# A change to a kernel

A Trainium2 kernel in Tile. Each change is traced through the code before it is run; then its result is given, and at the end why.

## The inputs

From the reference program:

~~~python
D_MODEL = 1024
BATCH = 1
SEQ = 256
DEPTH = 2
CTX_LEN = 256
GRID_W = 64
N_MIXERS = 2
ADA_CHUNKS = 6
NORM_EPS = 1e-6
HG_HEADS = 8
HG_DK = D_MODEL // HG_HEADS
HG_DV = D_MODEL // HG_HEADS
HG_CHUNK = 32
MLA_HEADS = 16
MLA_Q_LORA = 256
MLA_KV_LORA = 128
MLA_NOPE = 64
MLA_ROPE = 32
MLA_V = 64
MLA_QK = MLA_NOPE + MLA_ROPE
ROPE_THETA = 10000.0
Q_BLOCK = 128
MOE_GROUPS = 4
MOE_EXPERTS_PER_GROUP = 8
MOE_EXPERTS = MOE_GROUPS * MOE_EXPERTS_PER_GROUP
MOE_TOP_K = 2
MOE_FF = 512
MOE_BLOCK = 256
kernel_name = 'hybrid_hgrn2_mla_hmoe_dit'
_drawn_inputs = setup_inputs
def setup_inputs(seed: int = 0) -> dict:
    key = jax.random.key(seed)
    ks = jax.random.split(key, 25)
    n_hg = (DEPTH + 1) // 2
    n_mla = DEPTH // 2
    D = D_MODEL
    def nrm(k, shape, scale):
        return scale * jax.random.normal(k, shape, jnp.float32)
    return {
        'x': nrm(ks[0], (BATCH, SEQ, D), 1.0),
        'c': nrm(ks[1], (BATCH, D), 1.0),
        'ctx': nrm(ks[2], (BATCH, CTX_LEN, D), 1.0),
        'c_ctx': nrm(ks[3], (D,), 1.0),
        'ada_w': nrm(ks[4], (DEPTH, D, ADA_CHUNKS * D), 0.5 * D ** -0.5),
        'ada_b': nrm(ks[5], (DEPTH, ADA_CHUNKS * D), 0.02),
        'norm_mix_g': 1.0 + nrm(ks[6], (DEPTH, D), 0.02),
        'norm_ffn_g': 1.0 + nrm(ks[7], (DEPTH, D), 0.02),
        'hg_w_in': nrm(ks[8], (n_hg, D, 5 * D), D ** -0.5),
        'hg_lower_bounds': nrm(ks[9], (2, DEPTH + 1, D), 0.1),
        'hg_out_norm_g': 1.0 + nrm(ks[10], (n_hg, HG_DV), 0.02),
        'hg_w_out': nrm(ks[11], (n_hg, D, D), D ** -0.5),
        'mla_w_in': nrm(ks[12], (n_mla, D, MLA_Q_LORA + MLA_KV_LORA + MLA_ROPE), D ** -0.5),
        'mla_q_norm_g': 1.0 + nrm(ks[13], (n_mla, MLA_Q_LORA), 0.02),
        'mla_kv_norm_g': 1.0 + nrm(ks[14], (n_mla, MLA_KV_LORA), 0.02),
        'mla_w_qb': nrm(ks[15], (n_mla, MLA_Q_LORA, MLA_HEADS * MLA_QK), MLA_Q_LORA ** -0.5),
        'mla_w_kvb': nrm(ks[16], (n_mla, MLA_KV_LORA, MLA_HEADS * (MLA_NOPE + MLA_V)), MLA_KV_LORA ** -0.5),
        'mla_q_qknorm_g': 1.0 + nrm(ks[17], (n_mla, MLA_QK), 0.02),
        'mla_k_qknorm_g': 1.0 + nrm(ks[18], (n_mla, MLA_QK), 0.02),
        'mla_w_out': nrm(ks[19], (n_mla, MLA_HEADS * MLA_V, D), (MLA_HEADS * MLA_V) ** -0.5),
        'moe_w_group': nrm(ks[20], (DEPTH, D, MOE_GROUPS), D ** -0.5),
        'moe_w_expert': nrm(ks[21], (DEPTH, D, MOE_EXPERTS), D ** -0.5),
        'moe_w_gate': nrm(ks[22], (DEPTH, MOE_EXPERTS, D, MOE_FF), D ** -0.5),
        'moe_w_up': nrm(ks[23], (DEPTH, MOE_EXPERTS, D, MOE_FF), D ** -0.5),
        'moe_w_down': nrm(ks[24], (DEPTH, MOE_EXPERTS, MOE_FF, D), MOE_FF ** -0.5),
    }
def setup_inputs(seed=0):
    import zlib
    import numpy as np
    out = dict(_drawn_inputs(seed))
    spreads = {}
    factors = {'ctx': 2.773,
     'norm_mix_g': 6.807,
     'norm_ffn_g': 3.434,
     'hg_lower_bounds': 8.0,
     'hg_out_norm_g': 7.33,
     'mla_q_norm_g': 8.0,
     'mla_kv_norm_g': 8.0,
     'mla_q_qknorm_g': 8.0,
     'mla_k_qknorm_g': 8.0}
    for name, (base, spread) in spreads.items():
        noise = np.random.default_rng([zlib.crc32(name.encode()), seed]).standard_normal(out[name].shape)
        drawn = base * np.exp(spread * noise) if base else spread * noise
        out[name] = jnp.asarray(drawn.astype(out[name].dtype))
    for name, factor in factors.items():
        out[name] = (out[name] * factor).astype(out[name].dtype)
    return out
~~~

## The kernel

This version passes the check below. Parts that the changes do not touch are left out, as marked.

~~~python
from contextlib import ExitStack
import numpy as np
import concourse.bass as bass
import concourse.tile as tile
from concourse import mybir
from concourse.masks import make_identity
F32 = mybir.dt.float32
F32R = mybir.dt.float32r
F16 = mybir.dt.float16
BF16 = mybir.dt.bfloat16
I32 = mybir.dt.int32
U8 = mybir.dt.uint8
# ... lines 13 to 16 left out
DRAM = bass.MemoryType.DRAM
EPS = 1e-6
TABLE = "natural_log_exp_and_others"
D = 1024
T = 512
NH = 8
E = 32
CAP = 64
SM_SCALE = float(96 ** -0.5)
def prepare(inputs):
    a = {k: np.asarray(v) for k, v in inputs.items()}
    f = np.float32
    o = {}
    o["xall"] = np.concatenate([a["ctx"][0], a["x"][0]], axis=0)
    cc = np.stack([a["c"][0], a["c_ctx"]], axis=-1)
    o["cc"] = cc.reshape(8, 128, 2).transpose(1, 0, 2).reshape(128, 16)
    o["ada_w"] = a["ada_w"].reshape(2, 8, 128, 3, 2048).transpose(0, 3, 1, 2, 4).copy()
    o["ada_w"][0, 0] = a["ada_w"][0, :, 0:2048].reshape(8, 128, 2, 8, 128).transpose(3, 1, 0, 2, 4).reshape(8, 128, 2048)
    ab = np.zeros((2, 3, 4, 32, 512), f)
    ab[:, :, :, 0, :] = a["ada_b"].reshape(2, 3, 4, 512)
    ab[:, :, :, 1, :] = a["ada_b"].reshape(2, 3, 4, 512)
    o["ada_b"] = ab.reshape(2, 3, 128, 512)
    gf = np.zeros((2, 2, 32, 512), f)
    gf[:, :, 0, :] = a["norm_ffn_g"].reshape(2, 2, 512)
    gf[:, :, 1, :] = a["norm_ffn_g"].reshape(2, 2, 512)
    o["gffn"] = gf.reshape(2, 64, 512)
    cols = [a["norm_mix_g"].reshape(2, 8, 128).transpose(2, 0, 1).reshape(128, 16),
            a["hg_lower_bounds"].reshape(2, 3, 8, 128).transpose(3, 0, 1, 2).reshape(128, 48),
            a["hg_out_norm_g"].reshape(128, 1),
            a["mla_q_norm_g"].reshape(2, 128).T,
            a["mla_kv_norm_g"].reshape(128, 1),
            a["ada_b"][0, 0:2048].reshape(16, 128).T]
    o["cols"] = np.concatenate(cols, axis=1)
    w = a["hg_w_in"][0].reshape(8, 128, 5, 8, 128)
    wh = w[:, :, [1, 2, 0, 4]]
    o["hg_w"] = wh.transpose(3, 1, 2, 0, 4).reshape(8, 128, 4096)
    wv = a["hg_w_in"][0].reshape(8, 128, 5, 2, 512)[:, :, 3]
    o["hg_wv"] = wv.transpose(2, 1, 0, 3).reshape(2, 128, 4096)
    o["hg_wo"] = a["hg_w_out"][0].reshape(2, 4, 128, 1024).transpose(0, 2, 1, 3).reshape(2, 128, 4096)
    o["mla_wi"] = a["mla_w_in"][0].reshape(8, 128, 416).transpose(1, 0, 2)
    o["mla_wq"] = a["mla_w_qb"][0].reshape(2, 128, 1536).transpose(1, 0, 2)
    o["mla_wkv"] = a["mla_w_kvb"][0]
    o["mla_wo"] = a["mla_w_out"][0].reshape(2, 4, 128, 1024).transpose(0, 2, 1, 3).reshape(2, 128, 4096)
    o["qkg"] = np.concatenate([a["mla_q_qknorm_g"], a["mla_k_qknorm_g"]], axis=1)
    rows = np.repeat(np.arange(4), 64)
    colp = np.tile(np.arange(64), 4)
    inv = (f(10000.0) ** (-np.arange(0, 16, 2, dtype=f) / f(16))).astype(f)
    ang = np.stack([rows, colp], axis=-1).astype(f)[..., None] * inv
    cs = np.stack([np.cos(ang), np.sin(ang)], axis=0).astype(f).reshape(2, 2, 128, 1, 16)
    o["cs"] = np.repeat(cs, 4, axis=3).transpose(2, 0, 1, 3, 4).reshape(128, 256)
    rw = np.concatenate([a["moe_w_group"], a["moe_w_expert"]], axis=2)
# ... lines 68 to 74 stand in the diff
        self.ctx, self.tc, self.nc, self.I, self.out = ctx, tc, tc.nc, I, out
        self.dbg = dbg or {}
        self.slots = []
    def dump(self, name, ap):
        if name in self.dbg:
            self.nc.gpsimd.dma_start(self.dbg[name], ap)
    def setup(self):
        tc, nc, ctx, I = self.tc, self.nc, self.ctx, self.I
        nc.scalar.preload_act_table_set(TABLE)
        self.cp = cp = ctx.enter_context(tc.tile_pool(name="const", bufs=1))
        self.dp = ctx.enter_context(tc.tile_pool(name="dscr", bufs=1, space=DRAM))
        self.sp = ctx.enter_context(tc.tile_pool(name="small", bufs=2))
        self.ident = cp.tile([128, 128], F32, tag="ident", name="ident")
        make_identity(nc, self.ident)
        self.cols = cp.tile([128, 84], F32, tag="cols", name="cols")
        nc.scalar.dma_start(self.cols, I["cols"])
        nc.vector.tensor_scalar(self.cols[:, 76:84], self.cols[:, 76:84], 1.0, None, op0=ALU.add)
        self.cc = cp.tile([128, 16], F32, tag="cc", name="cc")
        nc.scalar.dma_start(self.cc, I["cc"])
        self.eps = cp.tile([128, 1], F32, tag="eps", name="eps")
        nc.vector.memset(self.eps, EPS)
        cS = self.cS = cp.tile([128, 8, 32], F32, tag="cS", name="cS")
        nc.vector.memset(cS, 0.0)
        sg = self.sp.tile([128, 16], F32, tag="sg16", name="sg16")
        self.sigmoid(sg, self.cc, -1)
        nc.vector.tensor_tensor(cS[:, :, 0:2], self.cc.rearrange("p (k v) -> p k v", v=2),
                                sg.rearrange("p (k v) -> p k v", v=2), op=ALU.mult)
        self.colA = [cp.tile([128, 8, 2], F32, tag=f"colA{l}", name=f"colA{l}") for l in range(2)]
        self.colB = [cp.tile([128, 8, 2], F32, tag=f"colB{l}", name=f"colB{l}") for l in range(2)]
        self.colAf = [cp.tile([128, 8, 2], F32, tag=f"colAf{l}", name=f"colAf{l}") for l in range(2)]
        self.colBf = [cp.tile([128, 8, 2], F32, tag=f"colBf{l}", name=f"colBf{l}") for l in range(2)]
        self.ada_d = [self.dp.tile([4, 2, 1024], F32, tag=f"adad{l}", name=f"adad{l}") for l in range(2)]
        self.iota = cp.tile([128, 512], F32, tag="iota", name="iota")
        with tc.tile_pool(name="iotap", bufs=1, reuse_waits="tile") as ip:
            iota_i = ip.tile([128, 512], I32, tag="iotai", name="iotai")
            nc.gpsimd.iota(iota_i, pattern=[[1, 512]], base=0, channel_multiplier=0)
            nc.vector.tensor_copy(self.iota, iota_i)
    def pst(self, tag, bufs=1):
        return self.ps.tile([128, 512], F32, tag=tag, name=tag, bufs=bufs)
    def mm(self):
        return self.pst("mm", 4)
    def sm(self):
        self.turn_sm += 1
        return self.pst(self.of_sm[self.turn_sm % len(self.of_sm)])
    def ac(self):
        self.turn_ac += 1
        return self.pst(self.of_ac[self.turn_ac % len(self.of_ac)])
    def banks(self, sm, ac):
        self.of_sm, self.of_ac, self.turn_sm, self.turn_ac = sm, ac, -1, -1
    def add_slots(self, st, name, n, side="left"):
        pool = st.enter_context(self.tc.tile_pool(name=name, bufs=1, side=side, reuse_waits="tile"))
        for _ in range(n):
            tag = f"w{len(self.slots)}"
            self.slots.append(pool.tile([128, 4096], F32, tag=tag, name=tag))
    def set_order(self, order):
        self.order, self.turn = order, 0
    def slot(self, i=None):
        if i is None:
# ... lines 133 to 135 left out
    def rstd(self, ss, n, w, tag):
        V, S = self.nc.vector, self.nc.scalar
# ... lines 138 to 140 left out
        V.tensor_scalar(m, ss, -0.5 / n, -0.5 * EPS, op0=ALU.mult, op1=ALU.add)
# ... lines 142 to 147 left out
        V.scalar_tensor_tensor(r, m, 1.5, r, op0=ALU.add, op1=ALU.mult)
# ... lines 149 to 155 left out
    def ada_first(self, j, ring):
        nc, I = self.nc, self.I
        w = ring.tile([128, 8, 256], F32, tag="aw", name="aw", bufs=4)
        nc.sync.dma_start(w.rearrange("p k n -> p (k n)"), I["ada_w"][0, 0, j])
        ps = self.ac()
# ... lines 161 to 165 left out
        pt = self.sm()
# ... lines 167 to 169 left out
        nc.vector.tensor_reduce(d, pt[:, 0:256].rearrange("p (z a r) -> p z r a", z=2, r=32)[:, :, 0:2, :], axis=AX.X, op=ALU.add)
        B, A = self.colB[0][:, j, :], self.colA[0][:, j, :]
        nc.vector.tensor_scalar(B, d[:, 0, :], self.cols[:, 68 + j:69 + j], None, op0=ALU.add)
        nc.vector.tensor_scalar(A, d[:, 1, :], self.cols[:, 76 + j:77 + j], self.cols[:, j:j + 1], op0=ALU.add, op1=ALU.mult)
    def ada_piece(self, l, g, k, ps, w, tmp):
        nc, I = self.nc, self.I
        nc.sync.dma_start(w, I["ada_w"][l, g, k])
# ... lines 177 to 184 left out
        (nc.scalar if l else nc.sync).dma_start(b, I["ada_b"][l, g])
        nc.vector.tensor_tensor(S, self.ada_ps, b, op=ALU.add)
        if g == 2:
            gf = gf[0:64]
            (nc.scalar if l else nc.sync).dma_start(gf, I["gffn"][l])
            nc.vector.scalar_tensor_tensor(S[0:64], S[0:64], 1.0, gf, op0=ALU.add, op1=ALU.mult)
        pt = self.sm()
# ... lines 192 to 196 left out
        if g == 0:
            col(self.colB[l], 0)
            gm = self.cols[:, l * 8:(l + 1) * 8].rearrange("p (a j) -> p a j", a=2)
            for v in range(2):
                nc.vector.scalar_tensor_tensor(self.colA[l][:, :, v].rearrange("p (a j) -> p a j", a=2), pv[:, 2:4, :, v],
                                               1.0, gm, op0=ALU.add, op1=ALU.mult)
# ... lines 203 to 219 left out
    def split(self, raw, pool, shape, bufs=3):
# ... lines 221 to 223 left out
        L = pool.tile(shape, F32R, tag="wL", name="wL", bufs=bufs)
        nc.vector.tensor_tensor(L, raw, H, op=ALU.subtract)
        return H, L
    def hgrn(self):
        tc, nc, I = self.tc, self.nc, self.I
        PE, V, S, G = nc.tensor, nc.vector, nc.scalar, nc.gpsimd
        with ExitStack() as left, ExitStack() as st:
# ... lines 231 to 237 left out
            def vstep(acc, k, H, L):
                c = slice(k % 2 * 512, k % 2 * 512 + 512)
                for tt in range(4):
                    ts = slice(tt * 128, tt * 128 + 128)
# ... lines 242 to 244 left out
            with tc.tile_pool(name="hin", bufs=1, side="right", reuse_waits="tile") as ip:
                ss = self.sp.tile([128, 4], F32, tag="ss", name="ss")
                xn = []
                for tt in range(4):
                    xi = ip.tile([128, 1024], F32, tag="xin", name="xin", bufs=4)
                    nc.sync.dma_start(xi, I["xall"][tt * 128:(tt + 1) * 128, :])
                    xn.append(xi)
                xT = ip.tile([128, 8, 512], F32, tag="xT", name="xT")
                for tt in range(4):
                    jk = xT[:, tt * 2:tt * 2 + 2, :].rearrange("p a b -> p (a b)")
# ... lines 255 to 257 left out
                def turn(k):
# ... lines 259 to 261 left out
                    (S.copy if k % 2 else V.tensor_copy)(xT[:, k, :], pt)
# ... lines 263 to 265 left out
                for k in range(8):
                    if k % 2 == 0:
                        c = slice(k * 512, k * 512 + 1024)
                        nc.sync.dma_start(raw[:, c], I["hg_wv"][0][:, c])
                    self.ada_first(k, ip)
                    h = ip.tile([128, 512], F32, tag="htmp", name="htmp", bufs=2)
                    for v in range(2):
                        c = slice(256 - 256 * v, 512 - 256 * v)
                        V.tensor_scalar(h[:, c], xT[:, k, c], self.colA[0][:, k, v:v + 1], self.colB[0][:, k, v:v + 1],
                                        op0=ALU.mult, op1=ALU.add)
# ... lines 276 to 280 left out
                for k in range(8):
                    if k % 2 == 0:
                        H, L = self.split(raw[:, k * 512:k * 512 + 1024], wp, [128, 1024])
                    vstep(acc, k, H, L)
            self.dump("hT", hH)
            cw = st.enter_context(tc.tile_pool(name="hgb", bufs=1, side="right", reuse_waits="tile"))
            m32 = cw.tile([128, 128], F32, tag="m32", name="m32")
            masks = []
            for d in range(2):
                sgn = 1 if d == 0 else -1
                nc.vector.memset(m32, 1.0)
                G.affine_select(out=m32, in_=m32, pattern=[[sgn, 128]], compare_op=ALU.is_ge, fill=0.0, base=0,
# ... lines 293 to 295 left out
                masks.append(m)
# ... lines 297 to 300 left out
            for b in scT:
                G.memset(b, 0.0)
# ... lines 303 to 314 left out
            V.tensor_tensor(om, e3[:, :, 1, :], e3[:, :, 2, :], op=ALU.add)
            V.tensor_tensor(mx, om, e3[:, :, 0, :], op=ALU.add)
# ... lines 317 to 325 left out
            def ada_some(n):
                for _ in range(n):
                    self.ada_piece(*ada_todo.pop(0), self.mm, aring.tile([128, 2048], F32, tag="aw", name="aw", bufs=2),
                                   lambda: [hp.tile([128, 512], F32, tag="adx", name=f"ad{t}", bufs=4) for t in "bsg"])
            def vproj(i, V4):
                acc_ = acc
                if i:
                    acc_, raw = [self.mm() for _ in range(4)], self.slot()
                    nc.sync.dma_start(raw, I["hg_wv"][i])
                    for q in range(4):
                        H, L = self.split(raw[:, q * 1024:(q + 1) * 1024], wp, [128, 1024])
# ... lines 337 to 341 left out
            def dir_pre(h, d, z):
# ... lines 343 to 345 left out
                G.memset(g[:, :, 0:1], 0.0)
# ... lines 347 to 349 left out
                V.tensor_tensor_scan(gf, smask.rearrange("p t j -> p (t j)"), gf, 0.0, op0=ALU.mult, op1=ALU.add)
# ... lines 351 to 376 left out
            def core(h, V4, hh, dd, sq, gs, dst):
                vs = slice(hh * 128, hh * 128 + 128)
                Sst, qts, scs = [], [], []
                both = cw.tile([128, 512], F32, tag="on", name="both")
                for d in range(2):
# ... lines 382 to 388 left out
                    qts.append(qt)
# ... lines 390 to 402 left out
                    scs.append(sc)
                    if d:
                        V.tensor_tensor(both, scs[0], sc, op=ALU.add)
                    order = [0, 1, 2, 3] if d == 0 else [1, 0, 3, 2]
                    pk = self.sm()
# ... lines 408 to 412 left out
                    pd = self.sm()
                    for i in range(3):
                        cs = slice(i * 128, i * 128 + 128)
# ... lines 416 to 418 left out
                    for i in range(1, 3):
                        V.scalar_tensor_tensor(ss[:, i, :], ss[:, i - 1, :], x["E"][:, order[i], 6:7], pd[:, i * 128:(i + 1) * 128],
                                               op0=ALU.mult, op1=ALU.add)
                    Sst.append((ss, {order[i + 1]: i for i in range(3)}))
                po = self.ac()
                for tt in range(4):
                    ts = slice(tt * 128, tt * 128 + 128)
                    ops = [(both[:, ts], V4[:, tt, vs])]
                    for d in range(2):
                        ss, pos = Sst[d]
                        if tt in pos:
                            ops.append((qts[d][:, ts], ss[:, pos[tt], :]))
                    for i, (l_, r_) in enumerate(ops):
                        PE.matmul(po[:, ts], l_, r_, start=(i == 0), stop=(i == len(ops) - 1))
                ssq = cw.tile([128, 4], F32, tag="ssq", name="ssq", bufs=2)
                on = cw.tile([128, 4, 128], F32, tag="on", name="on", bufs=1)
                for tt in range(4):
                    ts = slice(tt * 128, tt * 128 + 128)
# ... lines 437 to 440 left out
                pt = self.sm()
# ... lines 442 to 444 left out
            for h in range(8):
# ... lines 446 to 450 left out
                nc.sync.dma_start(raw, I["hg_w"][h])
                for q in range(4):
                    H, L = self.split(raw[:, q * 1024:(q + 1) * 1024], wp, [128, 1024])
                    p = self.mm()
                    for k in range(8):
                        c = slice(k * 128, k * 128 + 128)
# ... lines 457 to 459 left out
                    if q < 2:
                        dd.append(dir_pre(h, q, p))
# ... lines 462 to 472 left out
                def dst():
                    if h < 7:
                        return oT[:, h, :]
                    o7.append(cw.tile([128, 512], F32, tag="on", name="o7"))
# ... lines 477 to 483 left out
            for i in range(2):
                nc.sync.dma_start(wop[i], I["hg_wo"][i])
# ... lines 486 to 489 left out
            for h in range(8):
                o = oT[:, h, :] if h < 7 else o7[0]
                S.copy(oH[:, h, :], o)
                (V if h % 2 else G).tensor_tensor(oL[:, h, :], o, oH[:, h, :], op=ALU.subtract)
            for tt in range(4):
                S.dma_start(x[:, tt, :], I["xall"][tt * 128:(tt + 1) * 128, :])
            acc = [[self.mm(), self.mm()], [self.mm(), self.mm()]]
            parts = {}
            def out_proj(tts, hs, ns=(0, 1)):
                for h in hs:
                    if h not in parts:
                        parts[h] = self.split(wop[h // 4][:, (h % 4) * 1024:(h % 4) * 1024 + 1024], wp, [128, 1024])
                    H, L = parts[h]
                    for tt in tts:
                        ts = slice(tt * 128, tt * 128 + 128)
                        for n in ns:
                            c = slice(n * 512, n * 512 + 512)
# ... lines 507 to 516 left out
            acc += [[self.sm(), self.ac()], scP]
# ... lines 518 to 520 left out
            del parts[4]
# ... lines 522 to 538 left out
    def load_router(self, pool, l):
        self.rw = pool.tile([128, 8, 36], F32, tag="rw", name="rw")
        (self.nc.gpsimd if l else self.nc.sync).dma_start(self.rw, self.I["rw"][l])
    def router(self, pool, l, pb):
        PE, V, rw = self.nc.tensor, self.nc.vector, self.rw
# ... lines 544 to 548 left out
        for v in ([0] if l else [1, 0]):
            o = slice(64 + v * 64, 64 + v * 64 + 36)
# ... lines 551 to 555 left out
    def residual(self, tt, acc, row, n=None):
        nc, x = self.nc, self.x
        for n in range(2) if n is None else (n,):
            ns = slice(n * 512, n * 512 + 512)
            t = self.tmp()
            nc.vector.tensor_tensor(t, acc[n], row[n], op=ALU.mult)
            nc.vector.tensor_tensor(x[:, tt, ns], x[:, tt, ns], t, op=ALU.add)
    def tmp(self):
        return self.mp.tile([128, 512], F32, tag="tmp", name="tmp", bufs=2 if self.l else 3)
    def open_moe(self, l, NT):
        tc, nc = self.tc, self.nc
        PE, V = nc.tensor, nc.vector
# ... lines 568 to 571 left out
        self.mp = mp = st.enter_context(tc.tile_pool(name=f"moe{l}", bufs=1, side="right", reuse_waits="tile"))
# ... lines 573 to 601 left out
    def route_constants(self):
        G = self.nc.gpsimd
        G.tensor_scalar(self.rio, self.iota[:, 0:E], -1.0, float(E), op0=ALU.mult, op1=ALU.add)
        G.memset(self.far, -1e30)
        tri32 = self.tmp()[:, 0:128]
        G.memset(tri32, 1.0)
        G.affine_select(out=tri32, in_=tri32, pattern=[[1, 128]], compare_op=ALU.is_gt, fill=0.0, base=0, channel_multiplier=-1)
        G.tensor_copy(self.tri, tri32)
        G.memset(self.ones, 1.0)
    def turned(self, tt, b, S):
# ... lines 612 to 615 left out
        xT = self.xrT(tt, b)
        (S.copy if S is self.nc.scalar else S.tensor_copy)(xT.rearrange("p k t -> p (k t)"), pt)
        return xT
# ... lines 619 to 622 left out
    def turned_logits(self, lg, xT, b, v):
        for k in range(4):
            self.nc.tensor.matmul(lg[:, 0:36], xT[:, k, :], self.rwA[v][:, b * 4 + k, :], start=(b == 0 and k == 0),
                                  stop=(b == 1 and k == 3))
    def route_tile(self, tt, v):
        V, S = self.nc.vector, self.nc.scalar
# ... lines 629 to 634 left out
        V.scalar_tensor_tensor(self.lo[:, i, :], lg[:, 0:36], r, self.rb[v], op0=ALU.mult, op1=ALU.add)
# ... lines 636 to 640 left out
    def choice(self, tt):
        nc, rp, rio, Cb, V = self.nc, self.rp, self.rio, self.Cb, self.nc.vector
# ... lines 643 to 663 left out
        V.tensor_tensor(el.rearrange("p (g e) -> p g e", g=4), lo[:, 4:36].rearrange("p (g e) -> p g e", g=4),
                        other.rearrange("p (g o) -> p g o", o=1).to_broadcast([128, 4, 8]), op=ALU.add)
        yield
        for c in range(2):
# ... lines 668 to 671 left out
            if c == 0:
                V.scalar_tensor_tensor(el, a, -2e30, el, op0=ALU.mult, op1=ALU.add)
                yield
        V.tensor_tensor(Cb[:, i, :], self.A[0][:, i, :], self.A[1][:, i, :], op=ALU.add)
        yield
    def route_rank(self, tt):
        nc, Cb = self.nc, self.Cb
        PE, V = nc.tensor, nc.vector
# ... lines 680 to 684 left out
        V.scalar_tensor_tensor(self.Rm[:, i, :], pr[:, 0:E], 1.0, Cb[:, i, :], op0=ALU.add, op1=ALU.mult)
    def route_last(self, tt, acc, row):
        nc, x, rp = self.nc, self.x, self.rp
        PE, V, S, G = nc.tensor, nc.vector, nc.scalar, nc.gpsimd
        i = tt if self.NT == 4 else tt - 2
        ET = mybir.EngineType
        with self.tc.manual_schedule(engines={ET.DVE, ET.Activation}):
# ... lines 692 to 696 left out
            xT = [self.turned(tt, 0, V), None]
            S.activation(self.h2L[:, i, :], xt, AF.Square, accum_out=ss)
            xT[1] = self.turned(tt, 1, S)
# ... lines 700 to 703 left out
            for b in range(2):
                self.turned_logits(lg, xT[b], b, 0)
# ... lines 706 to 709 left out
            V.scalar_tensor_tensor(self.lo[:, i, :], lg[:, 0:36], r, self.rb[0], op0=ALU.mult, op1=ALU.add)
# ... lines 711 to 713 left out
    def route_pair(self, a, b, acc, finish):
        nc, x = self.nc, self.x
        V, S = nc.vector, nc.scalar
        ET = mybir.EngineType
        with self.tc.manual_schedule(engines={ET.PE, ET.DVE, ET.Activation}):
            ss = self.rp.tile([128, 2, 2], F32, tag="rs2", name="rs2")
            lg = {}
            def half(tt, n):
                ns = slice(n * 512, n * 512 + 512)
                V.tensor_tensor(x[:, tt, ns], x[:, tt, ns], acc[tt][n], op=ALU.add)
                S.activation(self.h2L[:, tt - a, ns], x[:, tt, ns], AF.Square, accum_out=ss[:, n, tt - a:tt - a + 1])
            finish(a, 0)
            finish(a, 1)
            half(a, 0)
            finish(b, 0)
            half(a, 1)
            x0 = self.turned(a, 0, S)
            finish(b, 1)
# ... lines 732 to 738 left out
            V.tensor_tensor(ss[:, 0, :], ss[:, 0, :], ss[:, 1, :], op=ALU.add)
# ... lines 740 to 745 left out
            for tt in (a, b):
                V.scalar_tensor_tensor(self.lo[:, tt - a, :], lg[tt][:, 0:36], r[tt], self.rb[0], op0=ALU.mult, op1=ALU.add)
# ... lines 748 to 754 left out
    def h2_parts(self, tt, n, v, r, pre=None):
        V, S, G = self.nc.vector, self.nc.scalar, self.nc.gpsimd
        i = tt if self.NT == 4 else tt - 2
        some = lambda t: t.rearrange("p (q m k) -> p m q k", m=2, k=4)[:, n]
# ... lines 759 to 762 left out
        else:
            if not pre:
                V.tensor_tensor(y, xt, some(self.rA[v]), op=ALU.mult)
            V.scalar_tensor_tensor(y, y, r, some(self.rB[v]), op0=ALU.mult, op1=ALU.add)
        yq = y.rearrange("p q k -> p k q")
        H, L = [h[:, i, n * 512:n * 512 + 512].rearrange("p (k q) -> p k q", k=4) for h in (self.h2H, self.h2L)]
        S.copy(H, yq)
        G.tensor_tensor(L, yq, H, op=ALU.subtract)
# ... lines 771 to 773 left out
    def select(self, rm, tt, by=1):
        iota1 = self.iota[:, 1:65].rearrange("p (a b j) -> p a b j", a=1, b=1)
        self.nc.vector.tensor_tensor(self.sel[:, tt:tt + by], iota1.to_broadcast([128, by, 4, 64]),
                                     rm[:, tt:tt + by].rearrange("p t (e o) -> p t e o", o=1).to_broadcast([128, by, 4, 64]),
                                     op=ALU.is_equal)
    def take(self, pt, b, tt):
        r, last = self.sel[:, tt].rearrange("p e j -> p (e j)"), tt == self.NT - 1
        for k in range(2):
            c = slice((b * 2 + k) * 128, (b * 2 + k + 1) * 128)
            o = pt[:, k * 256:(k + 1) * 256]
            self.nc.tensor.matmul(o, self.h2H[:, tt, c], r, start=(tt == 0 and k == 0), stop=False)
            self.nc.tensor.matmul(o, self.h2L[:, tt, c], r, start=False, stop=(last and k == 1))
    def take_early(self, tt):
        if tt == 0:
            self.early = 0
            self.banks(["p4", "p5"], ["p6", "p7"])
            self.pts = [self.sm(), self.sm(), self.ac(), self.ac()]
# ... lines 791 to 794 left out
    def moe(self):
        tc, nc, I, l, NT, mp = self.tc, self.nc, self.I, self.l, self.NT, self.mp
        PE, V, S, G = nc.tensor, nc.vector, nc.scalar, nc.gpsimd
        NTOK = NT * 128
        x = self.x if NT == 4 else self.x[:, 2:4, :]
        with self.moe_st, ExitStack() as st:
# ... lines 801 to 804 left out
            idxf = mp.tile([128, 16], F32, tag="idxf", name="idxf")
            wsl = mp.tile([128, 16], F32, tag="wsl", name="wsl")
# ... lines 807 to 817 left out
            def weights():
# ... lines 819 to 822 left out
                G.iota(toki, pattern=[[128, NT]], base=1, channel_multiplier=1)
# ... lines 824 to 827 left out
                V.tensor_scalar(den, e2, 1.0, None, op0=ALU.add)
# ... lines 829 to 831 left out
                for k in range(2):
                    z0, z1 = TW[k][:, :, 0, :], TW[k][:, :, 1, :]
                    V.tensor_tensor(z0, A[k], Rm, op=ALU.mult)
                    V.tensor_reduce(col(rank[k]), z0, axis=AX.X, op=ALU.add)
# ... lines 836 to 844 left out
            def tables():
                pt = self.ac()
                n = 0
                for k in range(2):
                    B = hid()[:, 0:NT * 128].rearrange("p (t a j) -> p t a j", t=NT, a=2)
                    V.tensor_tensor(B, iota1.to_broadcast([128, NT, 2, 64]),
                                    rank[k].rearrange("p (t a b) -> p t a b", a=1, b=1).to_broadcast([128, NT, 2, 64]), op=ALU.is_equal)
                    for tt in range(NT):
                        PE.matmul(pt[:, 0:64], B[:, tt].rearrange("p r j -> p (r j)"), TW[k][:, tt].rearrange("p a e -> p (a e)"),
                                  start=(n == 0), stop=(n == 2 * NT - 1))
                        n += 1
                for a in range(2):
                    hs = slice(a * 64, a * 64 + 64)
                    src = pt[hs, 0:64].rearrange("p (z i b) -> p z i b", z=2, b=2)
                    V.tensor_scalar(idxf[hs], src[:, 0, :, a], -1.0, None, op0=ALU.add)
                    V.tensor_copy(wsl[hs], src[:, 1, :, a])
            b2 = st.enter_context(tc.tile_pool(name=f"moec{l}", bufs=1, side="right", reuse_waits="tile"))
            if l:
                hid = lambda: self.x[:, 1, 0:512]
                hidT = lambda: self.x[:, 1, 512:1024].rearrange("p (j t) -> p j t", j=4)
            else:
                hid = self.tmp
                hidT = lambda: b2.tile([128, 4, 128], F32, tag="hT", name="hT", bufs=1)
            iota1 = self.iota[:, 1:65].rearrange("p (a b j) -> p a b j", a=1, b=1)
            def give(xT, pt, b):
                pv = pt.rearrange("p (k a j) -> p k a j", k=2, a=2)
                if l:
                    for k in range(2):
                        kk = b * 2 + k
                        cA, cB = [t[:, kk:kk + 1] for t in self.cAB]
                        S.activation(xT[0][:, kk, :], pv[:, k, 0, :], AF.Identity, scale=cA, bias=cB)
                        V.tensor_scalar(xT[1][:, kk, :], pv[:, k, 1, :], cA, cB, op0=ALU.mult, op1=ALU.add)
                else:
                    S.copy(xT[0][:, b * 2:b * 2 + 2, :], pv[:, :, 0, :])
                    V.tensor_copy(xT[1][:, b * 2:b * 2 + 2, :], pv[:, :, 1, :])
            def dispatch(rm, then=None):
                xT = [b2.tile([128, 8, 128], F32, tag="xT", name="xT", bufs=3) for _ in range(2)]
                if then:
                    for tt in range(self.early, NT - 1):
                        self.take_early(tt)
                    self.select(rm, NT - 1)
                    for b in range(4):
                        self.take(self.pts[b], b, NT - 1)
                        give(xT, self.pts[b], b)
                        if b:
                            then(xT, b * 2)
                else:
                    self.select(rm, 0, NT)
                    for b in range(4):
                        pt = self.sm()
                        for tt in range(NT):
# ... lines 896 to 912 stand in the diff
                    PE.matmul(p[a * 64:(a + 1) * 64, :], xT[:, k, a * 64:(a + 1) * 64], ws[a][:, k * 512:(k + 1) * 512],
                              start=(k == 0), stop=(k == 7))
            def write_out(ns):
                nc.sync.dma_start(self.out[0].rearrange("(t p) c -> p t c", t=2)[:, :, ns], x[:, :, ns])
            def write_out_part(n, w_):
# ... lines 918 to 929 stand in the diff
                Gm = b2.tile([128, NTOK], F32R, tag="G", name="G", bufs=1)
                V.tensor_scalar(Gm, self.iota[:, 0:NTOK], fc, None, op0=ALU.is_equal)
# ... lines 932 to 948 stand in the diff
                PE.matmul(pc, g, yH, start=True, stop=False)
# ... lines 950 to 975 stand in the diff
                    ws = wload(src, i)
                    p = self.mm()
                    for k in range(8):
                        product(p, xT, ws, k)
                    pgu.append(p)
                ws = wload(I["wd"], i)
                hi = hid()
# ... lines 983 to 989 stand in the diff
                    yH, yL = parts()
                    weighed(ps[n], wc, yH, yL)
                    yield
                    for tt in range(NT):
                        give_back(tt, n, 512, Gm, yH, yL, self.mm if tt == 2 else None)
            def fetch(q):
                xT = [b2.tile([128, 8, 128], F32, tag="xT", name="xT", bufs=3) for _ in range(2)]
                todo = list(range(4))
                self.select(Rm[:, :, q * 4:q * 4 + 4], 0, NT)
                def step():
                    b = todo.pop(0)
                    pt = self.sm()
                    for tt in range(NT):
                        self.take(pt, b, tt)
# ... lines 1004 to 1010 stand in the diff
                        xq = nxt
                    xT = xq[a]
                    one, last = 2 if i == 1 else i == 2, i == 15
                    if i:
                        ws = wload(I["wg"], i, 4 if one else 2 if last else 1, one=one == 2 and l == 0)
                        p = self.mm()
                        for k in range(8):
                            product(p, xT, ws, k)
                    else:
# ... lines 1020 to 1026 stand in the diff
                        fstep()
                        fstep()
                    ws = wload(I["wu"], i, 4 if one else 2 if last else 1, one=one == 2 and l == 1)
                    p = self.mm()
# ... lines 1031 to 1047 stand in the diff
                    cfx = mp.tile([128, 4], F32, tag="cfx", name="cfx")
                    rmx = mp.tile([128, NT, 4], F32, tag="rmx", name="rmx")
                    with tc.For_i(CAP, mxv, CAP) as b0:
                        for k in range(2):
                            V.tensor_scalar(rank[k], rank[k], -float(CAP), None, op0=ALU.add)
                        V.tensor_scalar(Rm, Rm, -float(CAP), None, op0=ALU.add)
                        tables()
                        with tc.For_i(0, 8, 1) as q:
                            qv = nc.values_load(quad_i[0:1, bass.ds(q, 1)], min_val=0, max_val=NTOK)
                            with tc.If(qv > b0):
                                V.tensor_copy(rmx, Rm[:, :, bass.ds(q * 4, 4)])
                                V.tensor_copy(cfx[:, 0:2], idxf[:, bass.ds(q * 2, 2)])
                                V.tensor_copy(cfx[:, 2:4], wsl[:, bass.ds(q * 2, 2)])
                                xT = dispatch(rmx)
                                for a in range(2):
                                    pair(q * 2 + a, xT[a], cfx[:, a:a + 1], cfx[:, 2 + a:3 + a])
                    if l:
                        write_out(slice(0, D))
            p, ws = self.mm(), wload(I["wg"], 0)
            xT = dispatch(Rm[:, :, 0:4], lambda t, k: [product(p, t[0], ws, j) for j in range(k - 2, k)])
            for k in (6, 7):
                product(p, xT[0], ws, k)
            weights()
            tables()
            ET = mybir.EngineType
            with tc.manual_schedule(engines={ET.PE, ET.DVE, ET.Activation}):
                stream(p, xT)
            if l == 0:
                self.mla_load()
                self.set_order([0, 1, 3])
            overflow()
            self.dump(f"xm{l}", x)
    def mla_load(self):
        nc, I = self.nc, self.I
        self.wi, self.wq, self.wkv = [self.slot(i) for i in (5, 2, 6)]
        nc.sync.dma_start(self.wi[:, 0:3328], I["mla_wi"].rearrange("p k n -> p (k n)"))
        PE, V = nc.tensor, nc.vector
        wi = self.wi[:, 0:3328].rearrange("p (k n) -> p k n", k=8)
        cB = self.wq[:, 3840:4096].rearrange("p (k r) -> p k r", k=8)
        V.memset(cB, 0.0)
        V.tensor_copy(cB[:, :, 0:2], self.colB[1])
        pb = self.mm()
        for k in range(8):
            a = k % 4
            PE.matmul(pb[a * 32:(a + 1) * 32, 0:416], cB[:, k, :], wi[:, k, :], start=(k < 4), stop=(k >= 4))
        nc.scalar.copy(self.wi[:, 3328:3744], pb[:, 0:416])
    def mla_bias(self, pool):
        nc = self.nc
        t = self.wi[:, 3328:3744]
        sel = pool.tile([128, 2], F32, tag="bsel", name="bsel")
        bw = {}
        for v, c0, o in ((1, 256, 3744), (0, 0, 3328)):
            nc.vector.tensor_reduce(sel[:, v:v + 1], self.ident[:, v:128:32], axis=AX.X, op=ALU.add)
# ... lines 1101 to 1105 left out
    def mla(self):
        tc, nc, I = self.tc, self.nc, self.I
        PE, V, S, G = nc.tensor, nc.vector, nc.scalar, nc.gpsimd
        x = self.x
        with ExitStack() as left, ExitStack() as right:
            self.banks(["p4", "p5"], ["p6"])
            al = left.enter_context(tc.tile_pool(name="al", bufs=1, reuse_waits="tile"))
            ar = right.enter_context(tc.tile_pool(name="ar", bufs=1, side="right", reuse_waits="tile"))
# ... lines 1114 to 1117 left out
            hT = s0[:, 0:2048].rearrange("p (b k t) -> p b k t", b=2, k=8)
            gq, gk = [wkv[:, c:c + 96].rearrange("p (o c) -> p o c", o=1) for c in (2048, 2144)]
            cs = wkv[:, 2240:2496].rearrange("p (z h a j) -> p z h a j", z=2, h=8, a=2)
            nc.sync.dma_start(wkv[:, 0:2048], I["mla_wkv"])
            nc.sync.dma_start(wkv[:, 2048:2240], I["qkg"].to_broadcast([128, 192]))
            nc.sync.dma_start(wkv[:, 2240:2496], I["cs"])
            wo = [self.slot(i) for i in (3, 4)]
            for t in (wq, *wo):
                G.tensor_copy(t[:, 0:1], x[:, 3, 1023:1024])
            nc.sync.dma_start(wq[:, 0:3072], I["mla_wq"].rearrange("p k n -> p (k n)"))
# ... lines 1128 to 1137 left out
            for tt in range(4):
                v = 0 if tt >= 2 else 1
                ts = slice(tt * 128, tt * 128 + 128)
                y = x[:, tt, :]
                for b in range(2):
                    pt = self.sm()
                    for k in range(4):
                        PE.transpose(pt[:, k * 128:(k + 1) * 128], y[:, (b * 4 + k) * 128:(b * 4 + k + 1) * 128], self.ident)
                    for k in range(4):
                        kk = b * 4 + k
                        self.scale(k, hT[:, tt % 2, kk, :], pt[:, k * 128:(k + 1) * 128], self.colA[1][:, kk, v:v + 1])
# ... lines 1149 to 1157 left out
                for k in range(8):
                    PE.matmul(p[:, c0:416], hT[:, tt % 2, k, :], wi[:, k, c0:416], start=(k == 0), stop=(k == 7))
                c = ar.tile([128, 512], F32, tag="pr", name="c", bufs=3)
                V.scalar_tensor_tensor(c[:, c0:416], p[:, c0:416], rx, bw[v], op0=ALU.mult, op1=ALU.add)
# ... lines 1162 to 1181 left out
            def rope(src, cs_, nh):
                v = src.rearrange("p h (a z j) -> p h a z j", a=2, z=2)
# ... lines 1184 to 1192 left out
                V.tensor_tensor(x2, x2, t1, op=ALU.add)
            for t in range(2):
                rope(kg[:, t + 2:t + 3, :], cs[:, :, 4 * t:4 * t + 1], 1)
            def prep(g):
# ... lines 1197 to 1208 left out
                V.tensor_reduce(sq, q2, axis=AX.X, op=ALU.add)
# ... lines 1210 to 1213 left out
                for t in range(2):
                    pt = self.sm()
# ... lines 1216 to 1230 left out
                V.tensor_reduce(sk.rearrange("p t (h o) -> p (t h) o", o=1), sqt, axis=AX.X, op=ALU.add)
                V.tensor_tensor(sk, sk, skr.rearrange("p (t o) -> p t o", o=1).to_broadcast([128, 4, 4]), op=ALU.add)
# ... lines 1233 to 1239 left out
                for j in range(4):
                    pt = self.sm()
# ... lines 1242 to 1245 left out
            def attend(g, qT, kT, vS):
                for j in range(2):
                    po = self.ac()
                    PTs = []
                    for hh in range(2):
                        h = 2 * j + hh
                        PT = ar.tile([128, 4, 256], F32, tag="PT", name="PT", bufs=4)
                        PTs.append(PT)
                        for t in range(2):
# ... lines 1255 to 1259 left out
                            sm = ar.tile([128, 1], F32, tag="smx", name="smx", bufs=8)
                            S.activation(pr, p, AF.Exp, bias=nm, accum_out=sm)
                            V.reciprocal(sm, sm)
                            V.tensor_scalar(pr, pr, sm, None, op0=ALU.mult)
                            pt = self.sm()
# ... lines 1265 to 1275 left out
            for i in range(5, 16):
                aw.append([s0[:, 2048:4096], *half(s5)][i % 3])
# ... lines 1278 to 1283 left out
            for g in range(4):
# ... lines 1285 to 1288 left out
                if g < 3:
                    ready.append(prep(g + 1))
                else:
                    for i in range(2):
                        nc.sync.dma_start(wo[i], I["mla_wo"][i])
                    gm = self.row(1, 0, 0, x[:, 1, :])
                    for j in range(8):
                        G.tensor_tensor(wo_(j), wo_(j), gm, op=ALU.mult)
                    H0, H1 = [ar.tile([128, 1024], F32R, tag=t, name="partH") for t in ("sqt", "q")]
                    L = ar.tile([128, 2048], F32R, tag="kk", name="partL")
                    parts = {0: (H0, L[:, 0:1024]), 1: (H1, L[:, 1024:2048])}
                    for j in range(2):
                        S.copy(parts[j][0], wo_(j))
                        G.tensor_tensor(parts[j][1], wo_(j), parts[j][0], op=ALU.subtract)
                attend(g, *ready[g])
            acc = [[self.mm(), self.mm()], [self.mm(), self.mm()]]
            def out_proj(tts, js, ns=(0, 1)):
                for j in js:
                    if j not in parts:
                        parts[j] = self.split(wo_(j), wp, [128, 1024], 3)
                    H, L = parts[j]
                    for t in tts:
                        ts = slice(t * 128, t * 128 + 128)
                        for n in ns:
                            c = slice(n * 512, n * 512 + 512)
# ... lines 1314 to 1327 left out
        self.ps = self.ctx.enter_context(self.tc.tile_pool(name="ps", bufs=1, space=PSUM, reuse_waits="tile"))
# ... lines 1329 to 1337 left out
def kernel(**inputs):
# ... lines 1339 to 1343 left out
    feeds, I = {}, {}
    for name, a in arrays.items():
        feeds[f"in_{name}_dram"] = a
        I[name] = nc.dram_tensor(f"in_{name}_dram", a.shape, mybir.dt.from_np(a.dtype), kind="ExternalInput").ap()
    out = nc.dram_tensor("out_0_dram", (1, 256, 1024), F32, kind="ExternalOutput").ap()
    with _tile.TileContext(nc) as tc, ExitStack() as ctx:
        K(ctx, tc, I, out).run()
    r = _run(nc, [feeds], core_ids=[0])
    return r.results[0]["out_0_dram"]
~~~

## The check

Each version is built for the chip and then run in the instruction-level simulator with its race detector on. The run must end, and the outputs must be finite and agree with the reference within bounds. A version can fail by a data race, a semaphore race, a deadlock, NaN or inf, wrong values, a read of memory that it has not written, or a refusal by the build. The simulator fills memory that was never written with NaN and refuses most reads of bytes that still belong to an earlier tile. Tile gives a tile its slot at its first write; tiles of one tag take their slots in the order in which the code first writes them, while other ready work may be reordered; a deadlock over slots is found when the kernel is built.

## Change 1, to the kernel above

~~~diff
--- before.py
+++ after.py
@@ -68,7 +68,8 @@
     o["rw"] = rw.reshape(2, 8, 128, 36).transpose(0, 2, 1, 3)
     o["wg"] = a["moe_w_gate"].reshape(2, 32, 128, 4096)
     o["wu"] = a["moe_w_up"].reshape(2, 32, 128, 4096)
-    o["wd"] = a["moe_w_down"].reshape(2, 32, 128, 4096)
+    wd = a["moe_w_down"].reshape(2, 32, 128, 4, 4, 256)
+    o["wd"] = wd.transpose(0, 1, 2, 4, 3, 5).reshape(2, 32, 128, 4096)
     return {k: np.ascontiguousarray(v) for k, v in o.items()}
 class K:
     def __init__(self, ctx, tc, I, out, dbg=None):
@@ -896,17 +897,14 @@
                             self.take(pt, b, tt)
                         give(xT, pt, b)
                 return xT
-            def wload(src, i, parts=1, by=1, one=False):
+            def wload(src, i, parts=1, one=False):
                 ws = [self.slot() for _ in range(2)]
                 turns = [(c, a) for c in range(parts) for a in range(2)]
                 for c, a in sorted(turns, key=lambda t: t[1]) if one else turns:
                     e = 2 * i + a
                     s_ = src[l, e] if isinstance(i, int) else src[l, bass.ds(e, 1)].rearrange("o p f -> (o p) f")
-                    if parts == 1:
-                        nc.sync.dma_start(ws[a], s_)
-                    else:
-                        w_, s_ = [t.rearrange("p (j n c) -> p j n c", j=by, n=parts)[:, :, c, :] for t in (ws[a], s_)]
-                        nc.sync.dma_start(w_, s_)
+                    f = slice(c * 4096 // parts, (c + 1) * 4096 // parts)
+                    nc.sync.dma_start(ws[a][:, f], s_[:, f])
                 return ws
             def product(p, xT, ws, k):
                 for a in range(2):
@@ -918,12 +916,12 @@
                 write_out(slice(n * w_, n * w_ + w_))
             def hidden(hi, p_up):
                 V.tensor_tensor(hi, hi, p_up, op=ALU.mult)
-            def turn_hidden(hi):
+            def turn_hidden(hi, hT=None):
                 pt = self.sm()
                 hv = hi.rearrange("p (q j) -> p j q", j=4)
                 for j in range(4):
                     PE.transpose(pt[:, j * 128:(j + 1) * 128], hv[:, j, :], self.ident)
-                hT = hidT()
+                hT = hidT() if hT is None else hT
                 S.copy(hT, pt.rearrange("p (j t) -> p j t", j=4))
                 return hT
             def onehot(fc):
@@ -932,17 +930,19 @@
                 return Gm
             def down(hT, ws, n, w_):
                 p = self.mm()[:, 0:w_]
+                m = w_ // 256
                 for j in range(4):
                     for a in range(2):
-                        PE.matmul(p[a * 64:(a + 1) * 64, :], hT[:, j, a * 64:(a + 1) * 64],
-                                  ws[a][:, j * 1024 + n * w_:j * 1024 + n * w_ + w_], start=(j == 0), stop=(j == 3))
+                        w = ws[a].rearrange("p (n j c) -> p j n c", n=4, j=4)[:, j, n * m:(n + 1) * m, :]
+                        PE.matmul(p[a * 64:(a + 1) * 64, :].rearrange("p (n c) -> p n c", n=m), hT[:, j, a * 64:(a + 1) * 64], w,
+                                  start=(j == 0), stop=(j == 3))
                 return p
             def weighed(p, wc, yH, yL):
                 S.activation(yH, p, AF.Copy, scale=wc)
                 V.scalar_tensor_tensor(yL, p, wc, yH, op0=ALU.mult, op1=ALU.subtract)
             def parts():
                 return [b2.tile([128, 512], F32R, tag=t, name=t, bufs=1) for t in ("yH", "yL")]
-            def give_back(tt, n, w_, Gm, yH, yL, bank=None, adder=V):
+            def give_back(tt, n, w_, Gm, yH, yL, bank=None):
                 ns = slice(n * w_, n * w_ + w_)
                 pc = (bank or self.ac)()[:, 0:w_]
                 g = Gm[:, tt * 128:(tt + 1) * 128]
@@ -950,26 +950,27 @@
                 PE.matmul(pc, g, yL, start=False, stop=True)
                 t = self.tmp()[:, 0:w_]
                 V.tensor_tensor(t, pc, rG[vec(tt)][:, ns], op=ALU.mult)
-                adder.tensor_tensor(x[:, tt, ns], x[:, tt, ns], t, op=ALU.add)
-            def finish(hT, Gm, ws, wc, last):
-                w_ = 256 if last else 512
-                def scatter(n, yH, yL):
+                V.tensor_tensor(x[:, tt, ns], x[:, tt, ns], t, op=ALU.add)
+            def finish(*todo, last=False):
+                yHL, wait = [], []
+                def scatter(n, w_, Gm, yH, yL, out):
                     for tt in range(NT):
-                        odd = last and tt % 2
-                        give_back(tt, n, w_, Gm, yH, yL, self.sm if odd else None, G if odd and n < 3 else V)
-                    if last and l:
+                        give_back(tt, n, w_, Gm, yH, yL, self.sm if tt % 2 else None)
+                    if out:
                         write_out_part(n, w_)
-                yHL, todo = [], []
-                for n in range(1024 // w_):
-                    p = down(hT, ws, n, w_)
-                    if n * w_ % 512 == 0:
-                        yHL = parts()
-                    yH, yL = [t[:, n * w_ % 512:n * w_ % 512 + w_] for t in yHL]
-                    weighed(p, wc, yH, yL)
-                    if todo:
-                        scatter(*todo.pop())
-                    todo.append((n, yH, yL))
-                scatter(*todo.pop())
+                for z, (hT, i, fc, ws, w_) in enumerate(todo):
+                    for n in range(1024 // w_):
+                        p = down(hT, ws, n, w_)
+                        if n * w_ % 512 == 0:
+                            yHL = parts()
+                        yH, yL = [t[:, n * w_ % 512:n * w_ % 512 + w_] for t in yHL]
+                        weighed(p, i, yH, yL)
+                        if wait:
+                            scatter(*wait.pop())
+                        if n == 0:
+                            Gm = onehot(fc)
+                        wait.append((n, w_, Gm, yH, yL, last and l and z == len(todo) - 1))
+                scatter(*wait.pop())
             def pair(i, xT, fc, wc):
                 pgu = []
                 for src in (I["wg"], I["wu"]):
@@ -983,7 +984,7 @@
                 S.activation(hi, pgu[0], AF.Silu)
                 hidden(hi, pgu[1])
                 hT = turn_hidden(hi)
-                finish(hT, onehot(fc), ws, wc, False)
+                finish((hT, wc, fc, ws, 512))
             def back(i, ps, Gm):
                 wc = wsl[:, i:i + 1]
                 for n in range(2):
@@ -1004,7 +1005,7 @@
                     give(xT, pt, b)
                 return xT, step
             def stream(p0, xT0):
-                bk, xq, nxt, fstep = iter(()), xT0, None, None
+                bk, xq, nxt, fstep, ends = iter(()), xT0, None, None, []
                 for i in range(16):
                     a, q = i % 2, i // 2
                     if i and a == 0:
@@ -1020,7 +1021,8 @@
                         p = p0
                     hi = hid()
                     S.activation(hi, p, AF.Silu)
-                    next(bk, None)
+                    if not last:
+                        next(bk, None)
                     if a == 0 and q < 7:
                         nxt, fstep = fetch(q + 1)
                     elif q < 7:
@@ -1031,17 +1033,23 @@
                     for k in range(8):
                         product(p, xT, ws, k)
                     hidden(hi, p)
-                    next(bk, None)
-                    hT = turn_hidden(hi)
+                    if not last:
+                        next(bk, None)
+                    hT = turn_hidden(hi, b2.tile([128, 4, 128], F32, tag="xT", name="hT2", bufs=3) if last else None)
                     if q < 7:
                         fstep()
-                    Gm = onehot(idxf[:, i:i + 1])
-                    ws = wload(I["wd"], i, 4 if last or one else 1, 4 if last else 1)
-                    if last:
-                        finish(hT, Gm, ws, wsl[:, i:i + 1], True)
-                    else:
+                    if i < 14:
+                        Gm = onehot(idxf[:, i:i + 1])
+                        ws = wload(I["wd"], i, 4 if one else 1)
                         bk = back(i, [down(hT, ws, n, 512) for n in range(2)], Gm)
                         next(bk)
+                    else:
+                        ends.append((hT, i))
+                todo = []
+                for hT, i in ends:
+                    w_ = 512 if l == 0 and i == 14 else 256
+                    todo.append((hT, wsl[:, i:i + 1], idxf[:, i:i + 1], wload(I["wd"], i, 1024 // w_), w_))
+                finish(*todo, last=True)
             def overflow():
                 mxv = nc.values_load(nblk_i[0:1, 0:1], min_val=0, max_val=NTOK)
                 with tc.If(mxv > CAP):
~~~

### Trace

1. Hunks in order.
 - `prepare`: `o["wd"]` is permuted on the host; each partition row is still 4096 wide.
 - `wload`: `by` goes, and every part becomes a contiguous column run of a slot.
 - `turn_hidden`: optional destination `hT`.
 - `down`: strided weight view and a 3-D view of the `mm` bank.
 - `give_back`: the `adder` parameter goes.
 - `finish`: takes several experts, with tags `yH`/`yL`/`G` (bufs=1) and banks from `ac` and `sm`.
 - `pair`: new call form.
 - `stream`: experts 14 and 15 are collected in `ends`, `hT2` takes tag `xT`, two `next(bk)` are skipped at i=15, and `wd` loads for both come after the loop.

2. Host layout against `down`. `a["moe_w_down"].reshape(2, 32, 128, 4, 4, 256)` indexes ff = 4p+j and column = 256n+c. After the transpose the row offset is n*1024 + j*256 + c. `down` views `"p (n j c) -> p j n c"` with n=4, j=4, so c=256, and takes `[:, j, n*m:(n+1)*m, :]`.
 - For w_=512, n=1: m=2, blocks 2 and 3, columns 512..1023.
 - For w_=256, n=3: m=1, block 3, columns 768..1023.

 `turn_hidden` pairs hidden column 4q+j with partition q, which is ff = 4p+j. The values agree for all three callers (`back`, `pair`, `stream`), all of which go through `down`.

3. Operand legality. The moving operand is [128, m, 256], at most 512 columns, with partitions from dim 0 stepping one row. The output `p[a*64:(a+1)*64, :]` viewed as (n, c) is contiguous in one bank. The Trainium skill's PSUM page limits one matmul output to one 2 KiB bank; 512 fp32 fit exactly. The a=0 and a=1 outputs sit in quadrants 0-1 and 2-3, so each `start` at j=0 clears only its own quadrants' bits.

4. `wload` pieces. parts=4: f = 0:1024, 1024:2048, and so on; parts=2: 0:2048, 2048:4096; parts=1: the whole row. The last slice always ends at 4096, so no byte is missed. For `wg`/`wu` the old split with `by=1` gave the same runs. For `wd` with parts=4 piece n is exactly column block n; with parts=2 piece n is blocks 2n and 2n+1. No call printed still passes `by`: the remaining ones use `parts` and `one=`. The dynamic `src[l, bass.ds(e, 1)]` is rearranged to [128, 4096] before `s_[:, f]`.

5. Do the two `wd` loads overwrite each other? `todo` issues four `slot()` calls before any `down`. With at least four slots in the order they are distinct. `mla_load` names slots 5, 2 and 6, so at least seven exist; `set_order([0, 1, 3])` comes only after `stream`. The order in force during `stream` and the body of `slot` are left out. Nothing printed makes it shorter than four. Wg14, wu14, wg15, wu15, wd14, wd15 each have readers issued earlier in code than any reuse, so the loads wait only backwards.

6. Is `hT` of 14 still alive when `finish` reads it? For l=0 `hidT` is tag `hT`, bufs=1; for l=1 it is `self.x[:, 1, 512:1024]`. At i=15 the copy goes to `hT2`, so neither is rewritten, and at l=1 `hi` of 15 touches only columns 0:512. Tag `xT`: the dispatch writes tiles 0 and 1, the seven fetches 2..15, and `hT2` is tile 16 in three slots. Tiles 14 and 15 belong to q=7; tile 13 was last read by the up product of i=13. A slot is free without waiting on anything later. Size [128,4,128] is under [128,8,128], so space does not grow.

7. Generator counts. `back(13)` runs one `next` at i=13 (weigh n=0). At i=14 the first `next` does give_back n=0 and weighs n=1, the second does give_back n=1. It is spent, so skipping at i=15 loses nothing. Expert 14 makes no `back`; it is in `ends`. All sixteen expert pairs are returned once.

8. `Gm` with bufs=1. z=0, n=0: `onehot` for 14 comes after the last read by `back(13)`. z=1, n=0: `scatter(*wait.pop())` precedes `Gm = onehot(fc)`, and the pending tuple carries the old `Gm`. So the last chunk of 14 uses its own matrix.

9. `yH`/`yL` with bufs=1: deadlock under `manual_schedule`? At l=0, z=0, n=1, `weighed` first-writes a new `yH`/`yL` before the code's `scatter` of n=0 reads the old pair. ACT and DVE then wait for PE, and DVE's reads of `pc` stand behind that wait. PE must therefore finish all four tiles of the scatter without DVE. Banks: tt=0 `ac`, tt=1 `sm`, tt=2 the other `ac`, tt=3 the other `sm`. `take_early` sets `["p4", "p5"], ["p6", "p7"]`, so four distinct banks; their earlier readers (the copy in `turn_hidden`, multiplications of `back(13)`, `give`) stand before this wait. PE proceeds, `Gm` was written by DVE before `weighed` of n=1, and the slots free.
 
 z=1, n=0: the pending scatter is 14's second half; its banks are freed by DVE reads of scatter n=0, which precede the new `weighed` in DVE order. z=1, n=1 shares the tile in its upper half, and n=2 opens a new one behind scatter n=1: again four banks, freed by scatter n=0. At l=1 NT=2, so each scatter takes only two banks. Whether lines 801-817 reset the banks is not printed.

10. `mm` bufs=4. `down` of chunk n precedes `weighed` of chunk n on PE and needs a slot whose readers are `weighed` calls at least four `mm` tiles back. Those wait at most on scatters already earlier in PE order. No cycle closes here.

11. Output. Only z=1 carries `out`, at l=1, w_=256: `write_out_part(n, 256)` follows both tiles' `x` additions for those columns. Expert 14 has been scattered into all columns by then, since its last scatter comes at z=1, n=0 before chunk 0 is even queued to `wait`. The additions move from G to V, all on one engine, and the DMA reads after them by tile dependency.

12. Overflow `pair`: one tuple, w_=512, `last=False`; `onehot` follows the first `weighed`, before the first scatter. Odd tt now uses `sm`, whose previous reader is the copy in `turn_hidden`. It lies outside the manual schedule, and four banks serve four tiles. `wload` in order [0,1,3] gives `wd` two distinct slots.

13. Weighing. No step found a fault. The riskiest new access is the write of a new `yH`/`yL` at each 512-wide chunk while the old pair is still awaited by a scatter. It closes by `self.sm if tt % 2 else None` over the four banks of `take_early`. The residue is the unseen slot order in `stream`. The forecast is that the version passes.

Verdict before the run: it passes the check (chance of passing: 87 in 100).

### Result

The version passed the check. It also gave the right result on a Trainium2 chip.

## Why change 1 passed

A near version deadlocked:

~~~text
DeadlockException: Deadlock detected!
Tile yH_6538 (needed by I-6540, InstActivation from kernel.py::941) is waiting for a slot of tag 'yH' (without tag= or offset=, a tile's tag is its name) of pool 'moec0' (bufs=1); all of that tag's slots are held by yH_6523.
Tile p7_6554 (needed by I-6555, InstMatmult from kernel.py::949) is waiting for a slot of tag 'p7' (without tag= or offset=, a tile's tag is its name) of pool 'ps' (bufs=1); all of that tag's slots are held by p7_6542.
If the tiles on a line above must be live at the same time, raise bufs= for their tag or give some of them another tag.
  line 1357, in kernel: with _tile.TileContext(nc) as tc, ExitStack() as ctx:
~~~

From that version to this one:

~~~diff
--- before.py
+++ after.py
@@ -956,5 +956,5 @@
                 def scatter(n, w_, Gm, yH, yL, out):
                     for tt in range(NT):
-                        give_back(tt, n, w_, Gm, yH, yL, self.sm if w_ < 512 and tt % 2 else None)
+                        give_back(tt, n, w_, Gm, yH, yL, self.sm if tt % 2 else None)
                     if out:
                         write_out_part(n, w_)
~~~

The riskiest place is `finish` at the 512-wide expert 14. `weighed(p, i, yH, yL)` for n=1 opens a new `yH`/`yL` pair (bufs=1) before `scatter(*wait.pop())` has read the old pair. At l=0, under `manual_schedule` of PE, DVE and ACT, the DVE half of `weighed` precedes every bank-freeing multiply of that scatter. PE must therefore run all four tiles' matmuls without DVE. `self.sm if tt % 2 else None` alternates `ac` and `sm`, two banks each (`["p4", "p5"], ["p6", "p7"]`), so four tiles find four banks.

The near version used `sm` only for `w_ < 512`, leaving p6 and p7. Its I-6540 (`S.activation` in `weighed`) waits for the slot held by yH_6523. I-6555, the give-back matmul, waits for p7, held by p7_6542. By the spacing of the ids, these are likely tt=2 and tt=0 of one scatter. p7_6542 is freed by the DVE multiply behind `weighed`; yH_6523 is freed by PE behind I-6555. The message names both waits, and the code closes the cycle. The rule comes from the code and the message: tiles in one scatter must not outnumber its banks while DVE is held.

The trace in hindsight. Step 9 decided it, naming the wait and the four banks that clear it (step 13 quotes the line); the near deadlock confirms it. False:
- Step 2, "all three callers (back, pair, stream)": `down` is called in `stream` and `finish`; `back` receives `ps`.
- Step 5, "Nothing printed makes it shorter than four": `self.set_order([0, 1, 3])` runs at l=0, before layer 1's stream; any reset is left out.
- Step 10, "whose readers are `weighed` calls": at l=0 expert 14's first `down` reuses the bank of expert 14's up product, read by `hidden`.
- Step 12, "whose previous reader is the copy in `turn_hidden`": that holds for one of the two `sm` banks in the first scatter; the other was last read by `give` or by a multiply of an earlier `give_back`.

Step 5 rested on left-out slot order and step 9 on unprinted bank resets. The pass settles both for the tested inputs.

To carry over. When a manually scheduled loop opens a new single-slot tile before the pending scatter has read the old one, count that scatter's PSUM banks against its tiles, because the engine that frees the banks may be queued behind the slot wait.
